# Hybrid block: feed-forward layers, state-space scan, windowed attention and gated merge

A Trainium2 kernel in Tile, and a series of changes to it. Each change is traced through the code, then its result is given.

The kernel keeps its activation as eight row blocks of two 512-column halves and runs feed-forward, state-space, attention, merge and projection parts on one core. The operands of `passes` and `scores` are split into an F32R `hi` and a residue `lo`, and `passes` sums three products per term in one PSUM bank. In `attend`, 64 (head, chunk) items move through `scores`, `soften`, `normalise`, `turn` and `values` at staggered iterations n, while `fill` steps generators that issue the matmuls for further queries and keys, for `glu` and for the first merge products. DRAM scratch (`sd`, `ya`, `gs`) carries intermediate halves; `fetch` and `fetched` bring those of `sd` and `ya` back as `hi` and `lo` tiles, and `load` in `merge` brings back those of `gs`. Tagged slots (48 in `b`, eight in `ps`, four in `st`) and tracked dependences order the engines.

## The inputs

The reference program's inputs, by name, type and shape:

~~~text
x: float32 [1, 1024, 1024]
ffn1_norm: float32 [1, 1024]
ffn1_w_gate: float32 [1, 1024, 2816]
ffn1_w_up: float32 [1, 1024, 2816]
ffn1_w_down: float32 [1, 2816, 1024]
mix_norm: float32 [1, 1024]
w_in: float32 [1, 1024, 4096]
ssm_a_re_fwd: float32 [1, 32, 64]
ssm_a_im_fwd: float32 [1, 32, 64]
ssm_log_dt_fwd: float32 [1, 32]
ssm_b_re_fwd: float32 [1, 32, 64, 16]
ssm_b_im_fwd: float32 [1, 32, 64, 16]
ssm_c_re_fwd: float32 [1, 32, 16, 64]
ssm_c_im_fwd: float32 [1, 32, 16, 64]
ssm_a_re_bwd: float32 [1, 32, 64]
ssm_a_im_bwd: float32 [1, 32, 64]
ssm_log_dt_bwd: float32 [1, 32]
ssm_b_re_bwd: float32 [1, 32, 64, 16]
ssm_b_im_bwd: float32 [1, 32, 64, 16]
ssm_c_re_bwd: float32 [1, 32, 16, 64]
ssm_c_im_bwd: float32 [1, 32, 16, 64]
ssm_d: float32 [1, 512]
ssm_w_glu: float32 [1, 512, 512]
ssm_b_glu: float32 [1, 512]
att_rpb: float32 [1, 8, 15, 31]
w_branch_ssm: float32 [1, 512, 1024]
w_branch_att: float32 [1, 512, 1024]
w_out: float32 [1, 1024, 1024]
ffn2_norm: float32 [1, 1024]
ffn2_w_gate: float32 [1, 1024, 2816]
ffn2_w_up: float32 [1, 1024, 2816]
ffn2_w_down: float32 [1, 2816, 1024]
final_norm: float32 [1024]
~~~

## The kernel

This version passes the check below. Parts that the changes do not touch are left out, as marked.

~~~python
import itertools
import math
import concourse.bass as bass
import concourse.tile as tile
from concourse import mybir
F32 = mybir.dt.float32
F32R = mybir.dt.float32r
I32 = mybir.dt.int32
AF = mybir.ActivationFunctionType
ALU = mybir.AluOpType
PSUM = bass.MemoryType.PSUM
DRAM = bass.MemoryType.DRAM
P = 128
KD = 8
NT = 1024
HALF = 512
NF = 22
BLOCKS = [1, 3, 3, 3, 3, 3, 3, 3]
EPS = 1e-6
BIG = 1e30
G1, GM, G2, GF, DS, BG = 0, 8, 16, 24, 32, 36
NVEC = 40
NG = 32
NB = 16
RL = 240
PACE = 6
LAG = 4
FILL = (24, 3, 3)
FETCH = 36
GLU = 43
LATE = 58
GELU = (12, 8)
LEAD = (40,110)
def hs(half):
    return slice(half * HALF, half * HALF + HALF)
class Weights:
    def __init__(self, nc, pool):
        self.nc, self.pool = nc, pool
        self.units, self.loaded, self.split, self.at = [], 0, 0, 0
        self.raw, self.parts = {}, {}
    def plan(self, src):
        self.units.append(src)
    def load(self, upto):
        while self.loaded < min(upto, len(self.units)):
            src = self.units[self.loaded]
            n = src.shape[1]
            raw = self.pool.tile([P, 1024], F32, tag="wr", name="wr", bufs=3)
            self.nc.sync.dma_start(out=raw[:, :n], in_=src)
            self.raw[self.loaded] = (raw, n)
            self.loaded += 1
    def _split(self, upto):
        nc = self.nc
        while self.split < min(upto, len(self.units)):
            self.load(self.split + 1)
            raw, n = self.raw.pop(self.split)
            hi = self.pool.tile([P, 1024], F32R, tag="wh", name="wh", bufs=4)
            lo = self.pool.tile([P, 1024], F32R, tag="wl", name="wl", bufs=4)
            nc.scalar.copy(hi[:, :n], raw[:, :n])
            nc.vector.tensor_tensor(out=lo[:, :n], in0=raw[:, :n], in1=hi[:, :n].bitcast(F32), op=ALU.subtract)
            self.parts[self.split] = (hi, lo)
            self.split += 1
            self.load(self.split + 3)
    def next(self, ahead=2):
        self._split(self.at + 1 + ahead)
        got = self.parts.pop(self.at)
        self.at += 1
        return got
class Body:
    def __init__(self, nc, tc, a, out, dbg=None):
        self.nc, self.tc, self.a, self.out, self.dbg = nc, tc, a, out, dbg or {}
    def mm(self, out, lhsT, rhs, start=True, stop=True):
        self.nc.tensor.matmul(out, lhsT, rhs, start=start, stop=stop)
    def bank(self, name="ps"):
        return self.psum.tile([P, HALF], F32, tag="ps", name=name, bufs=8)
    def pair(self, dt, name, pool=None, tag="b"):
        pool = pool or self.big
        return [pool.tile([P, HALF], dt, tag=tag, name=f"{name}{i}") for i in (0, 1)]
    def square_add(self, st, h, eng=None):
        nc = self.nc
        if "acc" not in st:
            st["acc"] = self.const.tile([P, HALF], F32, tag="acc", name="acc", bufs=2)
            nc.scalar.activation(out=st["acc"], in_=h, func=AF.Square)
        else:
            sq = self.const.tile([P, HALF], F32, tag="sq", name="sq", bufs=2)
            nc.scalar.activation(out=sq, in_=h, func=AF.Square)
            (eng or nc.gpsimd).tensor_tensor(out=st["acc"], in0=st["acc"], in1=sq, op=ALU.add)
    def rsqrt(self, y, ps, t, m):
        nc = self.nc
        nc.scalar.activation(out=t, in_=ps, func=AF.Sqrt, bias=self.eps[:, 0:1])
        nc.vector.tensor_scalar(out=m, in0=ps, scalar1=EPS, scalar2=None, op0=ALU.add)
        nc.vector.reciprocal(y, t)
        nc.vector.tensor_tensor(out=t, in0=y, in1=y, op=ALU.mult)
        nc.vector.scalar_tensor_tensor(out=t, in0=t, scalar=-0.5, in1=m, op0=ALU.mult, op1=ALU.mult)
        nc.vector.scalar_tensor_tensor(out=y, in0=t, scalar=1.5, in1=y, op0=ALU.add, op1=ALU.mult)
    def rstd(self, st, half, then=None):
        nc = self.nc
        ps = self.bank()
        for t in range(4):
            self.mm(ps[:, 2 * t : 2 * t + 2], st["acc"][:, t * P : t * P + P], self.ones[:, 0:2])
        new = lambda n: self.const.tile([P, 8], F32, tag=n, name=n, bufs=2)
        y = self.rt[half] = new("rt")
        self.rsqrt(y, ps[:, 0:8], new("rtt"), new("rtm"))
        diag = self.const.tile([P, HALF], F32, tag="sq", name="diag", bufs=2)
# ... lines 104 to 108 left out
        def spread():
            ps = self.bank()
            self.mm(ps, self.ones, diag)
            self.rs[half] = self.const.tile([P, HALF], F32, tag="rs", name="rs", bufs=2)
            nc.scalar.copy(self.rs[half], ps)
            if then:
                then()
        self.defer(1, spread)
    def enter(self, h, k, half, gcol, u, pool, tag):
        nc = self.nc
        n = 16 if tag == "act" else None
        hi = pool.tile([P, HALF], F32R, tag=tag, name="uh", bufs=n)
        lo = pool.tile([P, HALF], F32R, tag=tag, name="ul", bufs=n)
        g = self.vecs[:, gcol + k : gcol + k + 1]
        nc.scalar.activation(out=hi, in_=h[k][half], func=AF.Copy, scale=g)
        nc.vector.scalar_tensor_tensor(
            out=lo, in0=h[k][half], scalar=g, in1=hi.bitcast(F32), op0=ALU.mult, op1=ALU.subtract
        )
        u[0][k][half], u[1][k][half] = hi, lo
    def new_u(self):
        return [[None, None] for _ in range(KD)], [[None, None] for _ in range(KD)]
    def defer(self, n, fn):
        self.later.append([n, fn])
    def poke(self):
        for item in list(self.later):
            item[0] -= 1
            if item[0] <= 0:
                self.later.remove(item)
                item[1]()
    def split(self, hi, lo, x):
        self.nc.scalar.copy(hi, x)
        self.nc.vector.tensor_tensor(out=lo, in0=x, in1=hi.bitcast(F32), op=ALU.subtract)
    def normed(self, h, gcol, u, place):
        sts = [{}, {}]
        def parts(d, half):
            self.enter(h, d, half, gcol, u, *place[half])
        def done(d, half):
            if half == 0 and d:
                parts(d - 1, 0)
            self.square_add(sts[half], h[d][half])
            if d == KD - 1:
                if half == 0:
                    parts(d, 0)
                else:
                    for k in range(KD):
                        parts(k, 1)
                self.defer(2, lambda: self.rstd(sts[half], half))
        done.sts = sts
        return done
    def passes(self, banks, w, cols, xh, xl, ks, halves=(0, 1), first=True, last=True):
        wh, wl = w
        n = len(ks)
        for part, xs in ((wh, (xh, xl)), (wl, (xh,))):
            for i, k in enumerate(ks):
                for j, x in enumerate(xs):
                    for half in halves:
                        st = first and part is wh and i == 0 and j == 0
                        sp = last and part is wl and i == n - 1
                        self.mm(banks[half], part[:, cols(i)], x[k][half], st, sp)
                        yield
    def run(self, gen):
        for _ in gen:
            pass
# ... lines 172 to 184 left out
    def ffn(self, h, uh, ul, done, side, fresh=False):
# ... lines 186 to 188 left out
        def evac(f, gate, up, half):
            sg = self.tmp.tile([P, HALF], F32, tag="t1", name="sg", bufs=2)
            a = self.tmp.tile([P, HALF], F32, tag="t2", name="a", bufs=2)
            nc.vector.tensor_tensor(out=sg, in0=gate, in1=self.rs[half], op=ALU.mult)
            nc.scalar.activation(out=sg, in_=sg, func=AF.Silu)
            nc.vector.tensor_tensor(out=a, in0=up, in1=self.rs[half], op=ALU.mult)
            nc.vector.tensor_tensor(out=a, in0=a, in1=sg, op=ALU.mult)
            self.split(tile_f[f][0][half], tile_f[f][1][half], a)
        held, ended = [], []
        def settle():
            while held:
                evac(*held.pop(0))
# ... lines 201 to 261 left out
    def ssm_params(self, pool, keep):
        nc = self.nc
        raw = pool.tile([P, 3, NG], F32, name="sraw")
# ... lines 265 to 267 left out
        def new():
            count[0] += 1
            return pool.tile([P, NG], F32, tag="sp", name=f"sp{count[0]}", bufs=14)
        def tt(x, y, op, out=None):
            out = new() if out is None else out
            nc.vector.tensor_tensor(out=out, in0=x, in1=y, op=op)
            return out
        def ts(x, s1, op0, s2=None, op1=None, out=None):
            out = new() if out is None else out
            if op1 is None:
                nc.vector.tensor_scalar(out=out, in0=x, scalar1=s1, scalar2=None, op0=op0)
            else:
                nc.vector.tensor_scalar(out=out, in0=x, scalar1=s1, scalar2=s2, op0=op0, op1=op1)
            return out
        def stt(x, s, y, op0, op1, out=None):
            out = new() if out is None else out
            nc.vector.scalar_tensor_tensor(out=out, in0=x, scalar=s, in1=y, op0=op0, op1=op1)
            return out
        MAGIC = 12582912.0
        def nearest(x, scale):
            n = ts(x, scale, ALU.mult, MAGIC, ALU.add)
            return ts(n, MAGIC, ALU.subtract, out=n)
        def exp(x):
# ... lines 291 to 302 left out
            e = pool.tile([P, NG], I32, tag="se", name="se", bufs=1)
# ... lines 304 to 345 left out
        L = pool.tile([P, 2, 9, NG], F32, name="lpow")
        def cmul(o, x, y, n):
            t = pool.tile([P, 4, NG], F32, tag="sc", name="sc", bufs=2)
            u = pool.tile([P, 4, NG], F32, tag="sc", name="sc", bufs=2)
            t, u = t[:, :n], u[:, :n]
            tt(x[0], y[0], ALU.mult, out=t)
            tt(x[1], y[1], ALU.mult, out=u)
            tt(t, u, ALU.subtract, out=o[0])
            tt(x[0], y[1], ALU.mult, out=t)
            tt(x[1], y[0], ALU.mult, out=u)
            tt(t, u, ALU.add, out=o[1])
        def lam(k, n=1):
            return (L[:, 0, k : k + n, :], L[:, 1, k : k + n, :])
        def wide(k, n):
            return tuple(x.to_broadcast([P, n, NG]) for x in lam(k))
# ... lines 361 to 373 left out
        self.f = keep.tile([P, 2, NG], F32, name="sf")
# ... lines 375 to 382 left out
        self.rho = keep.tile([P, NG], F32, name="rho")
# ... lines 384 to 386 left out
        self.rot = keep.tile([P, 7, 2, NG], F32, name="rot")
# ... lines 388 to 394 left out
        self.PW = keep.tile([P, 2, 8, NG], F32, name="pw")
        self.PO = keep.tile([P, 2, 8, NG], F32, name="po")
# ... lines 397 to 402 left out
    def ssm_k0(self, q):
        nc, pool = self.nc, self.ssm
        gs = slice(8 * q, 8 * q + 8)
        bc = pool.tile([P, 8, 64], F32, name="k0bc", bufs=1)
        nc.sync.dma_start(out=bc, in_=self.a["ssm_bc"][:, gs, :])
        yield
        bb = pool.tile([P, 4, P], F32, name="k0bb", bufs=1)
        t = pool.tile([P, P], F32, tag="lt", name="k0t", bufs=1)
# ... lines 411 to 420 left out
        o = pool.tile([P, P], F32, name="k0o", bufs=1)
# ... lines 422 to 428 left out
    def bbar(self, ore, oim, bc, gs, t, eng):
        n = bc.shape[1]
        fr = self.f[:, 0, gs].unsqueeze(2).to_broadcast([P, n, 16])
        fi = self.f[:, 1, gs].unsqueeze(2).to_broadcast([P, n, 16])
        br, bi = bc[:, :, 0:16], bc[:, :, 16:32]
        m = lambda o, x, y, op: eng.tensor_tensor(out=o, in0=x, in1=y, op=op)
        m(ore, br, fr, ALU.mult)
        m(t, bi, fi, ALU.mult)
        m(ore, ore, t, ALU.subtract)
        m(oim, bi, fr, ALU.mult)
        m(t, br, fi, ALU.mult)
        m(oim, oim, t, ALU.add)
    def load_bc(self, b):
        self.bc = self.ssm.tile([P, 2, 64], F32, tag="bc", name="bc", bufs=2)
        self.nc.sync.dma_start(out=self.bc, in_=self.a["ssm_bc"][:, 2 * b : 2 * b + 2, :])
    def ssm_prep(self, b):
# ... lines 445 to 449 left out
        pad = pool.tile([P, 2, 2, 2, 16], F32, tag="pad", name="pad", bufs=1)
        bb = pool.tile([P, 2, 2, 16], F32, tag="bb", name="bb", bufs=1)
        t = pool.tile([P, 2, 16], F32, tag="bt", name="bt", bufs=1)
# ... lines 453 to 458 left out
        nci = pool.tile([P, 2, 16], F32, tag="nci", name="nci", bufs=1)
# ... lines 460 to 463 left out
        le = pool.tile([P, 2, 2, 8, 16], F32, tag="le", name="le", bufs=1)
        lo = pool.tile([P, 2, 2, 8, 16], F32, tag="lo", name="lo", bufs=4)
# ... lines 466 to 470 left out
        ):
            t = pool.tile([P, 2, 8, 16], F32, tag=tag, name=tag, bufs=1)
# ... lines 473 to 480 left out
    def ssm_table(self, b):
        nc, pool, st = self.nc, self.ssm, self.ss[b]
        m = lambda o, x, y, op: nc.vector.tensor_tensor(out=o, in0=x, in1=y, op=op)
        if b % 2 == 0:
            tab = self.tab = pool.tile([P, 2, 4, P], F32, tag="tab", name="tab", bufs=1)
# ... lines 486 to 488 left out
            for i in range(7):
# ... lines 490 to 492 left out
                y = pool.tile([P, 2, 4, 64], F32, tag="tb", name="ty", bufs=1)[:, :, :, 0:n]
# ... lines 494 to 499 left out
    def ssm_operands(self, b):
# ... lines 501 to 506 left out
        let = pool.tile([P, 2, 2, P], F32, tag="let", name="let", bufs=2)
# ... lines 508 to 519 left out
        o = pool.tile([32, 2, P], F32, tag="ko", name="ko", bufs=1)
# ... lines 521 to 524 left out
    def ssm_loads(self, b):
        nc, pool, st = self.nc, self.ssm, self.ss[b]
        st["m"] = pool.tile([P, 2, P], F32, tag="mm", name="sm", bufs=3)
        st["u"] = pool.tile([P, 2, P], F32, tag="su", name="su", bufs=3)
        nc.sync.dma_start(out=st["u"], in_=self.zs[b])
        for g in (0, 1):
            src = bass.AP(
                tensor=self.rows.tensor, offset=self.rows.offset + (2 * b + g) * 16 * RL, ap=[[16, 8], [RL, 16], [1, P]]
            )
            nc.sync.dma_start(out=st["m"][:, g], in_=src)
    def ssm_enter(self, b):
        nc, pool, st = self.nc, self.ssm, self.ss[b]
        ps = self.bank().rearrange("p (c g j) -> p c g j", c=2, g=2)
        for c in (0, 1):
            for g in (0, 1):
                self.mm(ps[:, c, g], st["let"][:, c, g], st["u"][:, g])
        e = pool.tile([P, 2, 2, P], F32, tag="ev", name="ev", bufs=1)
        nc.scalar.copy(e[0:64], ps[0:64])
        nc.scalar.copy(e[64:128].rearrange("p c g j -> p (c g) j"), ps[64:128].rearrange("p c g j -> p (c g) j")[:, :, ::-1])
        st["e"] = e
    def rotate(self, x, st):
        nc, pool = self.nc, self.ssm
        tab, gs = st["tab"]
        c = tab[:, 0, gs, :].rearrange("p g j -> p (g j)")
        s = tab[:, 1, gs, :].rearrange("p g j -> p (g j)")
        ta = pool.tile([P, 2, 2 * P], F32, tag="ta", name="ta", bufs=1)
        tb = pool.tile([P, 2, 2 * P], F32, tag="tb", name="tb", bufs=1)
        xx = x.rearrange("p c g j -> p c (g j)")
        nc.vector.tensor_tensor(out=ta, in0=xx, in1=c.unsqueeze(1).to_broadcast([P, 2, 2 * P]), op=ALU.mult)
        nc.vector.tensor_tensor(out=tb, in0=xx, in1=s.unsqueeze(1).to_broadcast([P, 2, 2 * P]), op=ALU.mult)
        return ta, tb
    def ssm_scan(self, b):
# ... lines 557 to 559 left out
        w = pool.tile([P, 2, 2, P], F32, tag="ev", name="ww", bufs=1)
# ... lines 561 to 581 left out
    def ssm_leave(self, b):
# ... lines 583 to 589 left out
        y = pool.tile([P, 2, P], F32, tag="sy", name="sy", bufs=1)
# ... lines 591 to 594 left out
    def ssm_steps(self):
        self.sx = self.ssm.tile([P, 2, 2, P], F32, name="sx", bufs=1)
# ... lines 597 to 647 left out
    def ssm_inputs(self, u, pool, side):
# ... lines 649 to 651 left out
        for c in range(4):
            w = W.next()
            z = pool.tile([P, NT], F32, tag="z", name="z", bufs=2)
            zv = z.rearrange("p (s r c) -> p c s r", s=8, r=16)
            waiting = []
            for halves in ((0,), (1,)) if c == 0 else ((0, 1),):
                banks = {half: self.bank() for half in halves}
                self.run(self.passes(banks, w, col, *u, range(KD), halves))
                self.poke()
                waiting += banks.items()
            while self.later:
                self.poke()
            for half, ps in waiting:
# ... lines 665 to 676 left out
    def gates(self, u):
        nc, W = self.nc, self.W
        for c in range(16):
            w = W.next()
            banks = [self.bank(), self.bank()]
            yield from self.passes(banks, w, lambda i: slice(i * P, i * P + P), *u, range(KD))
            for half in (0, 1):
                g = self.ssm.tile([P, HALF], F32, tag="g", name="g", bufs=2)
                nc.scalar.copy(g, banks[half])
                nc.sync.dma_start(out=self.gs[c, :, hs(half)], in_=g)
    def values(self, u, V):
        nc, W = self.nc, self.W
        for half in (0, 1):
            banks = [self.bank() for _ in range(4)]
            for q in range(4):
                wh, wl = W.next()
                for part, xs in ((wh, u), (wl, u[:1])):
                    for i in (0, 1):
                        k = 2 * q + i
                        for j, x in enumerate(xs):
                            for t in range(4):
                                self.mm(
                                    banks[t], x[k][half][:, t * P : t * P + P], part[:, i * HALF : i * HALF + HALF],
                                    k == 0 and j == 0 and part is wh, k == KD - 1 and part is wl,
                                )
                                yield
            for t in range(4):
                v = self.big.tile([P, HALF], F32, tag="b", name="V")
                nc.scalar.activation(out=v, in_=banks[t], func=AF.Copy, scale=self.rt[half][:, 2 * t : 2 * t + 1])
                V.append(v)
    def heads(self, u):
        nc, W = self.nc, self.W
        box = {}
        def queries_keys(hp, own, stage):
            got = []
            for which in (0, 1):
                w = W.next()
                banks = [self.bank(), self.bank()]
                if hp == 3 and which:
                    for k in range(KD):
                        yield from self.passes(
                            banks, w, lambda i: slice(k * P, k * P + P), *u, [k], (0, 1), k == 0, k == KD - 1
                        )
                else:
                    yield from self.passes(banks, w, lambda i: slice(i * P, i * P + P), *u, range(KD))
                place = (self.big, "b", None) if own else (self.mix, "qk", 8)
                hi, lo = ([place[0].tile([P, HALF], F32R, tag=place[1], name="qk", bufs=place[2]) for _ in (0, 1)] for _ in (0, 1))
                scale = 1.0 if which else -0.125
                for half in (0, 1):
                    t = stage.tile([P, HALF], F32, tag="st", name="qt", bufs=4)
                    nc.vector.tensor_tensor(out=t, in0=banks[half], in1=self.rs[half], op=ALU.mult)
                    nc.scalar.activation(out=hi[half], in_=t, func=AF.Copy, scale=scale)
                    nc.vector.scalar_tensor_tensor(
                        out=lo[half], in0=t, scalar=scale, in1=hi[half].bitcast(F32), op0=ALU.mult, op1=ALU.subtract
                    )
                got.append((hi, lo))
            box[hp] = got
        return queries_keys, box
    def attend(self, V, queries_keys, box, y, s, at):
        nc, pool = self.nc, self.mix
        def fill(n=0):
            for _ in range(n):
                if next(filler, "end") == "end" and not jobs and not loaded:
                    next(ahead, None)
        bm = self.bm
        def window(c):
            return max(c - 1, 0), min(c + 1, 7)
        def scores(h, c):
            (qh, ql), (kh, kl) = box[h // 2]
            e = h % 2
            r = slice(64 * e, 64 * e + 64)
            lo, hi = window(c)
            ps = self.bank()
            q = slice((c % 4) * P, (c % 4) * P + P)
            runs = []
            for half in (0, 1):
                a, b = max(lo, 4 * half), min(hi, 4 * half + 3)
                if a <= b:
                    runs.append((half, a, b))
            for half, a, b in runs:
                o = ps[:, (a - lo) * P : (b - lo + 1) * P]
                kk = slice((a - 4 * half) * P, (b - 4 * half + 1) * P)
                for i, (x, y) in enumerate(((qh, kh), (ql, kh), (qh, kl))):
                    self.mm(o, x[c // 4][r, q], y[half][r, kk], i == 0, i == 2)
            return ps
        def soften(h, c, ps):
            lo, hi = window(c)
            n = (hi - lo + 1) * P
            t = bm[h][0 if 0 < c < 7 else 1]
            f0 = P if c == 0 else 0
            s = pool.tile([P, 384], F32, tag="s", name="s", bufs=LAG + 2)
            sm = pool.tile([P, 4], F32, tag="sm", name="sm", bufs=LAG + 2)
            nc.vector.tensor_tensor_reduce(
                out=s[:, :n], in0=ps[:, :n], in1=t[:, f0 : f0 + n], scale=1.0, scalar=3.0e38,
                op0=ALU.add, op1=ALU.min, accum_out=sm[:, 0:1],
            )
            nc.scalar.activation(
                out=s[:, :n], in_=s[:, :n], func=AF.Exp, bias=sm[:, 0:1], scale=-1.0, accum_out=sm[:, 1:2]
            )
            return s, sm
        def normalise(c, got):
            s, sm = got
            lo, hi = window(c)
            n = (hi - lo + 1) * P
            nc.vector.reciprocal(sm[:, 2:3], sm[:, 1:2])
            nc.vector.tensor_scalar(out=s[:, :n], in0=s[:, :n], scalar1=sm[:, 2:3], scalar2=None, op0=ALU.mult)
            return s
        def turn(c, s):
            lo, hi = window(c)
            n = hi - lo + 1
            ps = self.bank()
            for i in range(n):
                nc.tensor.transpose(ps[:, i * P : i * P + P], s[:, i * P : i * P + P], self.ident)
            pt = pool.tile([P, 384], F32, tag="pt", name="pt", bufs=4)
            nc.scalar.copy(pt[:, : n * P], ps[:, : n * P])
            return pt
        out = {}
        def values(h, c, pt):
            lo, hi = window(c)
            r = slice(64 * (h % 2), 64 * (h % 2) + 64)
            half = c // 4
            if c % 4 == 0:
                out["ps"] = self.bank()
            o = out["ps"][r, (c % 4) * P : (c % 4) * P + P]
            d = slice(h * 64, h * 64 + 64)
            for i in range(lo, hi + 1):
                self.mm(o, V[i][:, d], pt[:, (i - lo) * P : (i - lo + 1) * P], i == lo, i == hi)
            if c % 4 == 3 and h < 6:
                t = pool.tile([P, HALF], F32, tag="yh", name="yh", bufs=2)
                nc.vector.tensor_copy(t[r], out["ps"][r])
                nc.sync.dma_start(out=self.ya[h // 2, r, hs(half)], in_=t[r])
            elif c % 4 == 3:
                for x in at:
                    if h == 6:
                        x[3][half] = self.big.tile([P, HALF], F32R, tag="b", name="at")
                self.split(at[0][3][half][r], at[1][3][half][r], out["ps"][r])
        items = [(h, c) for h in range(8) for c in range(8)]
        jobs = [(y, self.sd, i, half, 0.5) for i in range(4) for half in (0, 1)]
        jobs += [(at, self.ya, i, half, 1.0) for i in range(3) for half in (0, 1)]
        stage, loaded = {}, []
        end = len(items)
        held, ending = [], iter(())
        filler = itertools.chain(
            *(queries_keys(hp, hp % 2 == 0, pool) for hp in (1, 2, 3)), self.glu(y, held)
        )
        ahead = self.merge_ahead(at)
        for n in range(end + LAG + 2):
            if n % 8 == 4 and n // 8 + 1 < 8:
                self.bias(n // 8 + 1)
            fill(FILL[0] if n < 1 else 0)
            if n < end:
                stage[n] = soften(*items[n], scores(*items[n]))
            if n == end - 1:
                ending = self.glu_end(y, held, s)
            if 0 <= n - 1 < end:
                stage[n - 1] = normalise(items[n - 1][1], stage[n - 1])
            for _ in range(n >= end):
                next(ending, None)
            fill(FILL[1] + (n > GLU) + (n > LATE))
            if 0 <= n - LAG < end:
                stage[n - LAG] = turn(items[n - LAG][1], stage[n - LAG])
            fill(FILL[2] + (n > LATE))
            if 0 <= n - LAG - 2 < end:
                values(*items[n - LAG - 2], stage.pop(n - LAG - 2))
            for _ in range(2 * (n >= FETCH + 2) - (n > GLU)):
                if loaded:
                    self.fetched(loaded.pop(0))
            for _ in range(2 * (n >= FETCH) - (n > GLU)):
                if jobs and len(loaded) < 2 and (len(jobs) > 6 or n > GLU + 8 and len(jobs) > 2 or n > 57):
                    loaded.append(self.fetch(jobs.pop(0), pool))
        self.run(ahead)
        self.run(ending)
    def bias(self, h):
        nc, pool = self.nc, self.pre
        raw = pool.tile([P, 384], F32, tag="raw", name="raw", bufs=1)
        src = self.a["rpb"][h]
        nc.sync.dma_start(out=raw, in_=bass.AP(tensor=src.tensor, offset=src.offset, ap=[[1, P], [1, 384]]))
        self.bm[h] = []
        for i in (0, 1):
            t = pool.tile([P, 384], F32, tag="bm", name="bm", bufs=4)
            nc.gpsimd.tensor_tensor(out=t, in0=self.mask[:, i, :], in1=raw[:, ::-1], op=ALU.subtract)
            self.bm[h].append(t)
    def ssm_outputs(self, i):
        nc = self.nc
        y = self.tmp.tile([P, NT], F32, tag="y", name="y", bufs=2)
        nc.sync.dma_start(out=y, in_=self.ys[i * P : i * P + P])
        return y
    def gelu(self):
        nc = self.nc
        view = lambda x: x.rearrange("p (t r c) -> p c t r", t=4, r=16)
        ys, fs, qs = {}, {}, {}
        ys[0] = self.ssm_outputs(0)
        yield
        for n in range(9):
            i, j = n // 2, n % 2
            if n < 8:
                if j == 0:
                    if i < 3:
                        ys[i + 1] = self.ssm_outputs(i + 1)
                    fs[i] = [self.tmp.tile([P, HALF], F32, tag="yf", name="yf", bufs=4) for _ in (0, 1)]
                yj = ys[i][:, hs(j)]
                q = qs[n] = self.tmp.tile([P, HALF], F32, tag="gq", name="gq", bufs=2)
                nc.scalar.activation(out=q, in_=yj, func=AF.Square)
                nc.vector.tensor_scalar(out=q, in0=q, scalar1=0.044715, scalar2=1.0, op0=ALU.mult, op1=ALU.add)
                nc.vector.tensor_tensor(out=q, in0=q, in1=yj, op=ALU.mult)
            if n:
                i, j = (n - 1) // 2, (n - 1) % 2
                q, yj = qs.pop(n - 1), ys[i][:, hs(j)]
                nc.scalar.activation(out=q, in_=q, func=AF.Tanh, scale=math.sqrt(2.0 / math.pi))
                for half in (0, 1):
                    fv = fs[i][half].rearrange("p (c t r) -> p c t r", c=4, t=8)
                    c = slice(4 * half, 4 * half + 4)
                    nc.vector.scalar_tensor_tensor(
                        out=fv[:, :, 4 * j : 4 * j + 4], in0=view(q)[:, c], scalar=1.0, in1=view(yj)[:, c],
                        op0=ALU.add, op1=ALU.mult,
                    )
                if j:
                    for half in (0, 1):
                        nc.sync.dma_start(out=self.sd[i, :, hs(half)], in_=fs[i][half])
            yield
    def glu(self, y, held):
        nc, W = self.nc, self.W
        for d in range(4):
            w = W.next()
            banks = [self.bank(), self.bank()]
            yield from self.passes(banks, w, lambda i: slice(i * P, i * P + P), *y, range(4))
            for half in (0, 1):
                g = self.big.tile([P, HALF], F32, tag="b", name="gy")
                nc.scalar.activation(
                    out=g, in_=banks[half], func=AF.Identity, bias=self.vecs[:, BG + d : BG + d + 1]
                )
                held.append((d, half, g))
        for d, half, _ in held:
            t = self.big.tile([P, HALF], F32, tag="b", name="gt")
            hi, lo = (y[i][d][half].bitcast(F32) for i in (0, 1))
            nc.gpsimd.tensor_tensor(out=t, in0=hi, in1=lo, op=ALU.add)
            y[0][d][half] = t
    def glu_end(self, y, held, s):
        nc = self.nc
        def sigmoid(i):
            if i < len(held):
                nc.scalar.activation(out=held[i][2], in_=held[i][2], func=AF.Sigmoid)
        def times(i):
            if i < len(held):
                d, half, g = held[i]
                nc.vector.tensor_tensor(out=g, in0=g, in1=y[0][d][half], op=ALU.mult)
        sigmoid(0)
        sigmoid(1)
        times(0)
        for i, (d, half, g) in enumerate(held):
            sigmoid(i + 2)
            times(i + 1)
            hi, lo = (self.big.tile([P, HALF], F32R, tag="b", name="sp") for _ in (0, 1))
            self.split(hi, lo, g)
            s[0][d][half], s[1][d][half] = hi, lo
            yield
    def fetch(self, job, pool):
        t = pool.tile([P, HALF], F32, tag="st", name="ft", bufs=4)
        self.nc.sync.dma_start(out=t, in_=job[1][job[2], :, hs(job[3])])
        return job, t
    def fetched(self, got):
        (out, _, i, half, scale), t = got
        nc = self.nc
        hi, lo = (self.big.tile([P, HALF], F32R, tag="b", name="fp") for _ in (0, 1))
        nc.scalar.activation(out=hi, in_=t, func=AF.Copy, scale=scale)
        nc.vector.scalar_tensor_tensor(
            out=lo, in0=t, scalar=scale, in1=hi.bitcast(F32), op0=ALU.mult, op1=ALU.subtract
        )
        out[0][i][half], out[1][i][half] = hi, lo
    def merge_ahead(self, a):
        W = self.W
        ahead, ba = self.ahead = [W.next(), W.next(1)], {}
        for d in (0, 1):
            banks = [self.bank(), self.bank()]
            yield from self.passes(banks, ahead[d], lambda i: slice((4 + i) * P, (5 + i) * P), *a, range(3), (0, 1), True, False)
            for half in (0, 1):
                ba[d, half] = banks[half]
    def merge(self, s, a):
        nc, W = self.nc, self.W
        mh, ml, g, bs, ended = [], [], {}, {}, []
        def load():
            if loads:
                d, half = loads.pop(0)
                ready.append((d, half))
                for i in (0, 1):
                    t = self.tmp.tile([P, HALF], F32, tag="gl", name="gl", bufs=6) if d else self.big.tile(
                        [P, HALF], F32, tag="b", name="gl"
                    )
                    g[d, i, half] = t
                    nc.sync.dma_start(out=t, in_=self.gs[8 * i + d, :, hs(half)])
        def scaled(u):
            for i in (0, 1):
                t = g[u[0], i, u[1]]
                nc.vector.tensor_tensor(out=t, in0=t, in1=self.rs[u[1]], op=ALU.mult)
        def sigmoid(u):
            for i in (0, 1):
                t = g[u[0], i, u[1]]
                nc.scalar.activation(out=t, in_=t, func=AF.Sigmoid)
        def product(x, w, o, half, ks=range(4), ps=None):
            banks = {half: ps or self.bank()}
            col = lambda i: slice((o + ks[i]) * P, (o + ks[i]) * P + P)
            self.run(self.passes(banks, w, col, *x, ks, (half,), 0 in ks, 3 in ks))
            return banks[half]
        loads = [(d, half) for d in range(KD) for half in (0, 1)]
        ready = []
        for _ in range(5):
            load()
        for _ in range(4):
            scaled(ready[0])
            sigmoid(ready.pop(0))
        ahead, ba = self.ahead
        for d in (0, 1):
            for half in (0, 1):
                bs[d, half] = product(s, ahead[d], 0, half)
        W._split(W.at + 2)
        for d in range(KD):
            w = ahead.pop(0) if ahead else W.next()
            pool, tag, n = (self.big, "b", None) if d < 4 else (self.tmp, "act", 16)
            hi, lo = ([pool.tile([P, HALF], F32R, tag=tag, name="m", bufs=n) for _ in (0, 1)] for _ in (0, 1))
            for half in (0, 1):
                x, y = g.pop((d, 0, half)), g.pop((d, 1, half))
                ps = bs.pop((d, half)) if d < 2 else product(s, w, 0, half)
                nc.vector.tensor_tensor(out=x, in0=x, in1=ps, op=ALU.mult)
                ps = product(a, w, 4, half, (3,), ba.pop((d, half))) if d < 2 else product(a, w, 4, half)
                nc.vector.tensor_tensor(out=y, in0=y, in1=ps, op=ALU.mult)
                nc.gpsimd.tensor_tensor(out=x, in0=x, in1=y, op=ALU.add)
                while ended:
                    self.split(*ended.pop(0))
                ended.append((hi[half], lo[half], x))
                if d and ready:
                    scaled(ready[0])
                    sigmoid(ready.pop(0))
                if d and (d, half) > (1, 0):
                    load()
            mh.append(hi)
            ml.append(lo)
        self.split(*ended.pop(0))
        return mh, ml
    def project(self, m, h, done):
        nc, W = self.nc, self.W
        for half in (0, 1):
            for d in range(KD):
                w = W.next()
                ps = {half: self.bank()}
                self.run(self.passes(ps, w, lambda i: slice(i * P, i * P + P), *m, range(KD), (half,)))
                self.poke()
                nc.vector.tensor_tensor(out=h[d][half], in0=h[d][half], in1=ps[half], op=ALU.add)
                done(d, half)
    def build(self):
        nc, tc, a = self.nc, self.tc, self.a
        pool = lambda name, bufs=1, **kw: tc.tile_pool(name=name, bufs=bufs, **kw)
        with pool("const") as const, pool("w", 3) as wp, pool("big", 48) as big, pool("dram", space=DRAM) as dram, pool(
            "psum", 8, space=PSUM
        ) as psum, tc.manual_schedule():
            self.const, self.big, self.psum = const, big, psum
            self.later, self.rs, self.rt = [], {}, {}
            self.W = W = Weights(nc, wp)
            scratch = lambda name, shape: dram.tile(shape, F32, name=name)
# ... lines 1035 to 1046 left out
            self.vecs = const.tile([P, NVEC], F32, name="vecs")
# ... lines 1048 to 1054 left out
            self.ident = const.tile([P, P], F32, name="ident")
            nc.sync.dma_start(out=self.ident, in_=a["ident"])
            self.ones = const.tile([P, P], F32, name="ones")
            nc.vector.memset(self.ones, 1.0 / NT)
            self.eps = const.tile([P, 1], F32, name="eps")
# ... lines 1060 to 1062 left out
            with pool("ffn1", 2) as self.tmp:
                u = self.new_u()
                place = ((self.tmp, "act"), (big, "b"))
                for half in (0, 1):
                    for k in range(KD):
                        self.enter(h, k, half, G1, u, *place[half])
                        if half == 0 and k < 2:
                            W._split(k + 1)
                W._split(3)
                for half in (0, 1):
                    st = {}
                    for k in range(KD):
                        self.square_add(st, h[k][half], nc.vector if k % 3 else nc.gpsimd)
                    self.defer(6, lambda st=st, half=half: self.rstd(st, half))
                mix_done = self.normed(h, GM, um, ((big, "b"), (big, "b")))
                def done1(d, half):
                    mix_done(d, half)
                    nc.sync.dma_start(out=self.hd[d][:, hs(half)], in_=h[d][half])
                self.ffn(h, *u, done1, nothing, True)
            with pool("keep") as keep:
                with pool("sp") as sp:
                    g = self.ssm_params(sp, keep)
                    self.ssm_inputs(um, sp, lambda: (next(g, None), next(g, None), next(g, None)))
                    self.run(g)
                with pool("ssm") as self.ssm:
                    self.ss = {}
                    g = self.ssm_steps()
                    V = []
                    rest = itertools.chain(self.gates(um), self.values(um, V))
                    for n, _ in enumerate(rest):
                        if n % PACE == 0 and not LEAD[0] < n < LEAD[1] and next(g, "end") == "end":
                            break
                    self.run(g)
            yp, s, at = (([[None, None] for _ in range(4)], [[None, None] for _ in range(4)]) for _ in (0, 1, 2))
            with pool("pre") as self.pre:
                self.bm = {}
                self.mask = self.pre.tile([P, 2, 384], F32, name="mask")
# ... lines 1100 to 1121 left out
                def finish(half):
                    for k in range(KD):
                        t = h[k][half]
                        eng = nc.vector if half and k % 3 < 2 else nc.gpsimd
                        eng.tensor_tensor(out=t, in0=t, in1=self.rs[half], op=ALU.mult)
                        nc.sync.dma_start(out=self.out[k][:, hs(half)], in_=t)
                def done2(d, half):
                    t = h[d][half]
                    self.square_add(sts[half], t, nc.vector if half else nc.gpsimd)
                    nc.scalar.activation(out=t, in_=t, func=AF.Copy, scale=self.vecs[:, GF + d : GF + d + 1])
                    if d == KD - 1:
                        self.defer(1, lambda: self.rstd(sts[half], half, lambda: finish(half)))
# ... lines 1134 to 1140 left out
    def tiles(w, n=P):
        k, m = w.shape
        return c(w.reshape(k // P, P, m // n, n).transpose(2, 1, 0, 3).reshape(m // n, P, k // P * n))
# ... lines 1144 to 1182 left out
def program(nc, arrays):
    a = {
        n: nc.dram_tensor(f"in_{n}", v.shape, mybir.dt.from_np(v.dtype), kind="ExternalInput").ap()
        for n, v in arrays.items()
    }
    out = nc.dram_tensor("out", (KD, P, NT), F32, kind="ExternalOutput").ap()
    with tile.TileContext(nc) as tc:
        Body(nc, tc, a, out).build()
def kernel(**inputs):
    import numpy as np
    import concourse.bacc as bacc
    from concourse.bass_utils import run_bass_kernel_spmd
    arrays = layout(inputs)
    nc = bacc.Bacc("TRN2", target_bir_lowering=False, num_devices=1)
    program(nc, arrays)
    r = run_bass_kernel_spmd(nc, [{f"in_{n}": v for n, v in arrays.items()}], core_ids=[0])
    y = np.asarray(r.results[0]["out"]).reshape(1024, 64, 16).transpose(2, 1, 0).reshape(1, 1024, 1024)
    return np.ascontiguousarray(y)
~~~

## The check

Each version is built for the chip and then run in the instruction-level simulator with its race detector on. The run must end, and the outputs must be finite and agree with the reference within bounds. A version can fail by a data race (a PSUM bank conflict among them), a semaphore race, a deadlock, NaN or inf, wrong values, a read of memory that it has not written, or a refusal by the build. The simulator fills memory that was never written with NaN and refuses most reads of bytes that still belong to an earlier tile. Tile gives a tile its slot at its first write; tiles of one tag take their slots in the order in which the code first writes them, while other ready work may be reordered; a deadlock over slots is found when the kernel is built.

## Change 1, to the kernel above

~~~diff
--- before.py
+++ after.py
@@ -839,10 +839,10 @@
             if 0 <= n - LAG - 2 < end:
                 values(*items[n - LAG - 2], stage.pop(n - LAG - 2))
             for _ in range(2 * (n >= FETCH + 2) - (n > GLU)):
-                if loaded:
+                if loaded and (len(jobs) != 4 or n > LATE):
                     self.fetched(loaded.pop(0))
             for _ in range(2 * (n >= FETCH) - (n > GLU)):
-                if jobs and len(loaded) < 2 and (len(jobs) > 6 or n > GLU + 8 and len(jobs) > 2 or n > 57):
+                if jobs and len(loaded) < 2:
                     loaded.append(self.fetch(jobs.pop(0), pool))
         self.run(ahead)
         self.run(ending)
~~~

The change lets `fetch` run whenever `loaded` has fewer than two entries, and holds `fetched` back while `jobs` has four entries until `n` passes `LATE`. Two things are to be checked: whether the four `st` slots serve the later `qt` tiles while `ft` tiles wait in `loaded`, and whether every `ya` block is stored by `values` before its fetch and reaches `at` before `merge_ahead` reads it.

`st` has `bufs=4` and serves `qt` and `ft`. Calls on `filler` number 30 + 6n after iteration n up to 43, where the 288 matmuls of `queries_keys` end. The eight `y` jobs leave `loaded` in pairs at n = 38 to 41. At n = 41 two `ya[0]` tiles are fetched, `jobs` falls to four, and they wait until n = 59 and 60. The only later `qt` tiles are the two of call 289, at n = 44. They take the other two slots and are freed by their own activation and `scalar_tensor_tensor`, so four slots suffice.

`values` handles item (h, c) at n = 8h + c + 6 and, for h below 6, stores when `c % 4 == 3`. The halves of `ya[0]` are complete at n = 17 and 21, of `ya[1]` at 33 and 37, of `ya[2]` at 49 and 53. Their fetches fall at n = 41, then 59 and 60, then 61 and 62, each behind its store. `fetched` fills `at` at n = 59 to 64. `next(ahead, None)` requires `not jobs and not loaded`, first true in `fill` at n = 65, so `merge_ahead` reads finished entries.

Verdict: it passes the check.

Result: the version passed the check.

## Change 2, on top of change 1

~~~diff
--- before.py
+++ after.py
@@ -736,8 +736,8 @@
         nc, pool = self.nc, self.mix
         def fill(n=0):
             for _ in range(n):
-                if next(filler, "end") == "end" and not jobs and not loaded:
-                    next(ahead, None)
+                if next(filler, "end") == "end":
+                    return
         bm = self.bm
         def window(c):
             return max(c - 1, 0), min(c + 1, 7)
@@ -817,9 +817,8 @@
         end = len(items)
         held, ending = [], iter(())
         filler = itertools.chain(
-            *(queries_keys(hp, hp % 2 == 0, pool) for hp in (1, 2, 3)), self.glu(y, held)
+            *(queries_keys(hp, hp % 2 == 0, pool) for hp in (1, 2, 3)), self.glu(y, held), self.merge_ahead(at)
         )
-        ahead = self.merge_ahead(at)
         for n in range(end + LAG + 2):
             if n % 8 == 4 and n // 8 + 1 < 8:
                 self.bias(n // 8 + 1)
@@ -827,24 +826,24 @@
             if n < end:
                 stage[n] = soften(*items[n], scores(*items[n]))
             if n == end - 1:
-                ending = self.glu_end(y, held, s)
+                ending = self.glu_end(held, s)
             if 0 <= n - 1 < end:
                 stage[n - 1] = normalise(items[n - 1][1], stage[n - 1])
-            for _ in range(n >= end):
+            if n >= end:
                 next(ending, None)
-            fill(FILL[1] + (n > GLU) + (n > LATE))
+            fill(FILL[1] + (n > GLU))
             if 0 <= n - LAG < end:
                 stage[n - LAG] = turn(items[n - LAG][1], stage[n - LAG])
-            fill(FILL[2] + (n > LATE))
+            fill(FILL[2])
             if 0 <= n - LAG - 2 < end:
                 values(*items[n - LAG - 2], stage.pop(n - LAG - 2))
-            for _ in range(2 * (n >= FETCH + 2) - (n > GLU)):
+            for _ in range((n >= FETCH + 2) + (n < GLU)):
                 if loaded and (len(jobs) != 4 or n > LATE):
                     self.fetched(loaded.pop(0))
-            for _ in range(2 * (n >= FETCH) - (n > GLU)):
+            for _ in range((n >= FETCH) + (n < GLU)):
                 if jobs and len(loaded) < 2:
                     loaded.append(self.fetch(jobs.pop(0), pool))
-        self.run(ahead)
+        self.run(filler)
         self.run(ending)
     def bias(self, h):
         nc, pool = self.nc, self.pre
@@ -901,33 +900,23 @@
             banks = [self.bank(), self.bank()]
             yield from self.passes(banks, w, lambda i: slice(i * P, i * P + P), *y, range(4))
             for half in (0, 1):
-                g = self.big.tile([P, HALF], F32, tag="b", name="gy")
+                t, g = (self.big.tile([P, HALF], F32, tag="b", name="gy") for _ in (0, 1))
                 nc.scalar.activation(
                     out=g, in_=banks[half], func=AF.Identity, bias=self.vecs[:, BG + d : BG + d + 1]
                 )
-                held.append((d, half, g))
-        for d, half, _ in held:
-            t = self.big.tile([P, HALF], F32, tag="b", name="gt")
-            hi, lo = (y[i][d][half].bitcast(F32) for i in (0, 1))
-            nc.gpsimd.tensor_tensor(out=t, in0=hi, in1=lo, op=ALU.add)
-            y[0][d][half] = t
-    def glu_end(self, y, held, s):
+                nc.gpsimd.tensor_tensor(
+                    out=t, in0=y[0][d][half].bitcast(F32), in1=y[1][d][half].bitcast(F32), op=ALU.add
+                )
+                held.append((d, half, g, t))
+    def glu_end(self, held, s):
         nc = self.nc
-        def sigmoid(i):
-            if i < len(held):
-                nc.scalar.activation(out=held[i][2], in_=held[i][2], func=AF.Sigmoid)
-        def times(i):
-            if i < len(held):
-                d, half, g = held[i]
-                nc.vector.tensor_tensor(out=g, in0=g, in1=y[0][d][half], op=ALU.mult)
-        sigmoid(0)
-        sigmoid(1)
-        times(0)
-        for i, (d, half, g) in enumerate(held):
-            sigmoid(i + 2)
-            times(i + 1)
+        for _, _, g, _ in held:
+            nc.scalar.activation(out=g, in_=g, func=AF.Sigmoid)
+        yield
+        for d, half, g, t in held:
+            nc.vector.tensor_tensor(out=t, in0=t, in1=g, op=ALU.mult)
             hi, lo = (self.big.tile([P, HALF], F32R, tag="b", name="sp") for _ in (0, 1))
-            self.split(hi, lo, g)
+            self.split(hi, lo, t)
             s[0][d][half], s[1][d][half] = hi, lo
             yield
     def fetch(self, job, pool):
@@ -953,7 +942,7 @@
                 ba[d, half] = banks[half]
     def merge(self, s, a):
         nc, W = self.nc, self.W
-        mh, ml, g, bs, ended = [], [], {}, {}, []
+        mh, ml, g, bs = [], [], {}, {}
         def load():
             if loads:
                 d, half = loads.pop(0)
@@ -988,7 +977,6 @@
         for d in (0, 1):
             for half in (0, 1):
                 bs[d, half] = product(s, ahead[d], 0, half)
-        W._split(W.at + 2)
         for d in range(KD):
             w = ahead.pop(0) if ahead else W.next()
             pool, tag, n = (self.big, "b", None) if d < 4 else (self.tmp, "act", 16)
@@ -1000,17 +988,16 @@
                 ps = product(a, w, 4, half, (3,), ba.pop((d, half))) if d < 2 else product(a, w, 4, half)
                 nc.vector.tensor_tensor(out=y, in0=y, in1=ps, op=ALU.mult)
                 nc.gpsimd.tensor_tensor(out=x, in0=x, in1=y, op=ALU.add)
-                while ended:
-                    self.split(*ended.pop(0))
-                ended.append((hi[half], lo[half], x))
-                if d and ready:
-                    scaled(ready[0])
-                    sigmoid(ready.pop(0))
-                if d and (d, half) > (1, 0):
+                u = ready.pop(0) if d and ready else None
+                if u:
+                    scaled(u)
+                self.split(hi[half], lo[half], x)
+                if u:
+                    sigmoid(u)
+                if d:
                     load()
             mh.append(hi)
             ml.append(lo)
-        self.split(*ended.pop(0))
         return mh, ml
     def project(self, m, h, done):
         nc, W = self.nc, self.W
~~~

The change chains `merge_ahead` onto `filler`, sets new per-iteration counts for `fetch` and `fetched`, forms the hi-plus-lo sum inside `glu`, and splits each product in `merge` at once. Two things are to be checked: whether tag `b` has a slot for each tile that `fetched` writes at its place in code order, and whether `values` stores each `ya` block before `fetch` reads it.

Tag `b` has 48 slots. `um` holds 32, `V` eight, and head pair 0's queries and keys, eight, since even pairs get `own` (`hp % 2 == 0`; the call for pair 0 is not printed). Below n = 36 `(n >= FETCH) + (n < GLU)` is 1, as is the count for `fetched`, so the first `fp` comes at n = 1 and finds 48 of 48 held.

Even if freed, after the `scores` of n = 15, pair 0's eight would serve only four jobs. The fifth `fp` pair needs `um`, which `queries_keys` reads until matmul 288 at n = 43. Pair 3's banks come, in tag `ps`, after the bank of `scores(2, 0)` at n = 16. That call reads `box[1]`, whose keys need the `qt` tiles of n = 12. In tag `st` these stand behind the fifth to eighth `ft`, which fill all four slots and are freed only by their `fp` pairs. The circle closes and the build stops.

`values` stores the first half of `ya[0]` at n = 9 and 17, yet job nine fetches it at n = 8. That second fault, a read of unwritten data, would show in a run, which the deadlock in the build precludes.

Verdict: it deadlocks.

Result: the version deadlocked.

~~~text
DeadlockException: Deadlock detected!
Tile fp_9077 (needed by I-9079, InstActivation from kernel.py::930) is waiting for a slot of tag 'b' of pool 'big' (bufs=48); all of that tag's slots are held by V_8626, V_8628, V_8630, V_8632, V_8822, V_8824, V_8826, V_8828, qk_8929, qk_8930, qk_8931, qk_8932, qk_8997, qk_8998, qk_8999, qk_9000, uh_4541, uh_4577, uh_4585, uh_4621, uh_4629, uh_4665, uh_4673, uh_4680, uh_4844, uh_4848, uh_4852, uh_4856, uh_4860, uh_4864, uh_4868, uh_4872, ul_4542, ul_4578, ul_4586, ul_4622, ul_4630, ul_4666, ul_4674, ul_4681, ul_4845, ul_4849, ul_4853, ul_4857, ul_4861, ul_4865, ul_4869, ul_4873.
[cut]
~~~

## Change 3, on top of change 1

~~~diff
--- before.py
+++ after.py
@@ -827,10 +827,10 @@
             if n < end:
                 stage[n] = soften(*items[n], scores(*items[n]))
             if n == end - 1:
-                ending = self.glu_end(y, held, s)
+                ending = self.glu_end(held, s)
             if 0 <= n - 1 < end:
                 stage[n - 1] = normalise(items[n - 1][1], stage[n - 1])
-            for _ in range(n >= end):
+            if n >= end:
                 next(ending, None)
             fill(FILL[1] + (n > GLU) + (n > LATE))
             if 0 <= n - LAG < end:
@@ -901,33 +901,23 @@
             banks = [self.bank(), self.bank()]
             yield from self.passes(banks, w, lambda i: slice(i * P, i * P + P), *y, range(4))
             for half in (0, 1):
-                g = self.big.tile([P, HALF], F32, tag="b", name="gy")
+                t, g = (self.big.tile([P, HALF], F32, tag="b", name="gy") for _ in (0, 1))
                 nc.scalar.activation(
                     out=g, in_=banks[half], func=AF.Identity, bias=self.vecs[:, BG + d : BG + d + 1]
                 )
-                held.append((d, half, g))
-        for d, half, _ in held:
-            t = self.big.tile([P, HALF], F32, tag="b", name="gt")
-            hi, lo = (y[i][d][half].bitcast(F32) for i in (0, 1))
-            nc.gpsimd.tensor_tensor(out=t, in0=hi, in1=lo, op=ALU.add)
-            y[0][d][half] = t
-    def glu_end(self, y, held, s):
+                nc.gpsimd.tensor_tensor(
+                    out=t, in0=y[0][d][half].bitcast(F32), in1=y[1][d][half].bitcast(F32), op=ALU.add
+                )
+                held.append((d, half, g, t))
+    def glu_end(self, held, s):
         nc = self.nc
-        def sigmoid(i):
-            if i < len(held):
-                nc.scalar.activation(out=held[i][2], in_=held[i][2], func=AF.Sigmoid)
-        def times(i):
-            if i < len(held):
-                d, half, g = held[i]
-                nc.vector.tensor_tensor(out=g, in0=g, in1=y[0][d][half], op=ALU.mult)
-        sigmoid(0)
-        sigmoid(1)
-        times(0)
-        for i, (d, half, g) in enumerate(held):
-            sigmoid(i + 2)
-            times(i + 1)
+        for _, _, g, _ in held:
+            nc.scalar.activation(out=g, in_=g, func=AF.Sigmoid)
+        yield
+        for d, half, g, t in held:
+            nc.vector.tensor_tensor(out=t, in0=t, in1=g, op=ALU.mult)
             hi, lo = (self.big.tile([P, HALF], F32R, tag="b", name="sp") for _ in (0, 1))
-            self.split(hi, lo, g)
+            self.split(hi, lo, t)
             s[0][d][half], s[1][d][half] = hi, lo
             yield
     def fetch(self, job, pool):
@@ -953,7 +943,7 @@
                 ba[d, half] = banks[half]
     def merge(self, s, a):
         nc, W = self.nc, self.W
-        mh, ml, g, bs, ended = [], [], {}, {}, []
+        mh, ml, g, bs = [], [], {}, {}
         def load():
             if loads:
                 d, half = loads.pop(0)
@@ -988,7 +978,6 @@
         for d in (0, 1):
             for half in (0, 1):
                 bs[d, half] = product(s, ahead[d], 0, half)
-        W._split(W.at + 2)
         for d in range(KD):
             w = ahead.pop(0) if ahead else W.next()
             pool, tag, n = (self.big, "b", None) if d < 4 else (self.tmp, "act", 16)
@@ -1000,17 +989,16 @@
                 ps = product(a, w, 4, half, (3,), ba.pop((d, half))) if d < 2 else product(a, w, 4, half)
                 nc.vector.tensor_tensor(out=y, in0=y, in1=ps, op=ALU.mult)
                 nc.gpsimd.tensor_tensor(out=x, in0=x, in1=y, op=ALU.add)
-                while ended:
-                    self.split(*ended.pop(0))
-                ended.append((hi[half], lo[half], x))
-                if d and ready:
-                    scaled(ready[0])
-                    sigmoid(ready.pop(0))
-                if d and (d, half) > (1, 0):
+                u = ready.pop(0) if d and ready else None
+                if u:
+                    scaled(u)
+                self.split(hi[half], lo[half], x)
+                if u:
+                    sigmoid(u)
+                if d:
                     load()
             mh.append(hi)
             ml.append(lo)
-        self.split(*ended.pop(0))
         return mh, ml
     def project(self, m, h, done):
         nc, W = self.nc, self.W
~~~

The change forms the hi-plus-lo sum in `glu` beside each gate tile, runs all sigmoids first in `glu_end`, and makes `merge` split each product at once and load from `d` equal to 1. Two things are to be checked: whether tag `b` has slots for the sixteen `gy` tiles where `glu` writes them, and whether a `gl` slot is released before each `load` in `merge` needs it.

`queries_keys` issues its last of 288 matmuls at n = 43, which frees the 32 `um` tiles. Seven calls per iteration follow, so `glu` writes four `gy` tiles at each of n = 47, 50, 54 and 57. At n = 47 tag `b` holds eight `V`, sixteen `y`, at most eight of pair 2's queries and keys, and four `gy`: 36 of 48. Pair 2 ends with `scores` at n = 47, so n = 57 has 8 + 16 + 16 and two `at` tiles from `values`: 42. Then `y` is freed, and the other fourteen `at` tiles bring the total to 40. Each `glu_end` step adds two `sp` and frees one `t` and one `g`.

`gl` has six slots, filled before the loop by units (1, 0), (1, 1) and (2, 0), two tiles each. At (1, 0) the GpSimd add is the last reader of `y`, and `self.split(hi[half], lo[half], x)` the last of `x`. Both precede `load()`, so (2, 1) takes their two slots. Every later step likewise frees two before taking two, and `scaled` and `sigmoid` treat each unit two steps ahead of its use.

Verdict: it passes the check.

Result: the version passed the check.

## Change 4, to the kernel above

~~~diff
--- before.py
+++ after.py
@@ -919,7 +919,7 @@
         def times(i):
             if i < len(held):
                 d, half, g = held[i]
-                nc.vector.tensor_tensor(out=g, in0=g, in1=y[0][d][half], op=ALU.mult)
+                nc.vector.tensor_tensor(out=g, in0=g, in1=y[1][d][half].bitcast(F32), op=ALU.mult)
         sigmoid(0)
         sigmoid(1)
         times(0)
@@ -953,7 +953,7 @@
                 ba[d, half] = banks[half]
     def merge(self, s, a):
         nc, W = self.nc, self.W
-        mh, ml, g, bs, ended = [], [], {}, {}, []
+        mh, ml, g, bs = [], [], {}, {}
         def load():
             if loads:
                 d, half = loads.pop(0)
@@ -1000,17 +1000,16 @@
                 ps = product(a, w, 4, half, (3,), ba.pop((d, half))) if d < 2 else product(a, w, 4, half)
                 nc.vector.tensor_tensor(out=y, in0=y, in1=ps, op=ALU.mult)
                 nc.gpsimd.tensor_tensor(out=x, in0=x, in1=y, op=ALU.add)
-                while ended:
-                    self.split(*ended.pop(0))
-                ended.append((hi[half], lo[half], x))
-                if d and ready:
-                    scaled(ready[0])
-                    sigmoid(ready.pop(0))
-                if d and (d, half) > (1, 0):
+                u = ready.pop(0) if d and ready else None
+                if u:
+                    scaled(u)
+                self.split(hi[half], lo[half], x)
+                if u:
+                    sigmoid(u)
+                if d:
                     load()
             mh.append(hi)
             ml.append(lo)
-        self.split(*ended.pop(0))
         return mh, ml
     def project(self, m, h, done):
         nc, W = self.nc, self.W
~~~

The change makes `times` in `glu_end` multiply by `y[1][d][half]` instead of `y[0][d][half]`, and makes `merge` split each product at once and load from `d` equal to 1. Two things are to be checked: whether a `gl` slot is released before each `load` in `merge` needs it, and whether `y[1][d][half]` holds the full value that the gate must multiply when `times` reads it.

`gl` has six slots, and a `load` with `d` of 1 or more takes two. The five loads before the loop put (0, 0) and (0, 1) in tag `b` and fill `gl` with (1, 0), (1, 1) and (2, 0). At step (1, 0) the GpSimd add reads `y` for the last time, and `self.split(hi[half], lo[half], x)` reads `x` for the last time, both ahead of `load()`. Unit (2, 1) gets those two slots, and each later step frees two before it takes two. This place holds.

`fetched` builds `y` from `t`: `hi` is the scaled copy in F32R, and `lo` is scaled `t` minus `hi`, only the residue that `hi` lost. The closing loop of `glu` adds the two and assigns `y[0][d][half] = t`. It reads `y[1][d][half]` but does not write it, so that entry stays `lo`.

`times` now forms `g` times that residue. The shapes agree and the data was written, so nothing is refused, and the sum in `t` has no reader. `split` passes the product into `s`, so `merge` receives a state-space branch without its main part. The output is finite and wrong.

Verdict: it gives wrong values.

Result: the version gave wrong values.

~~~text
output 0 (1, 1024, 1024): relative error 1.432e-01 (under 2e-2 is asked for); farthest at (0, 539, 610): -324.4781494140625 for -190.12283325195312
~~~

## Change 5, on top of change 3

~~~diff
--- before.py
+++ after.py
@@ -27,8 +27,6 @@
 LAG = 4
 FILL = (24, 3, 3)
 FETCH = 36
-GLU = 43
-LATE = 58
 GELU = (12, 8)
 LEAD = (40,110)
 def hs(half):
@@ -736,8 +734,8 @@
         nc, pool = self.nc, self.mix
         def fill(n=0):
             for _ in range(n):
-                if next(filler, "end") == "end" and not jobs and not loaded:
-                    next(ahead, None)
+                if next(filler, "end") == "end":
+                    return
         bm = self.bm
         def window(c):
             return max(c - 1, 0), min(c + 1, 7)
@@ -816,10 +814,7 @@
         stage, loaded = {}, []
         end = len(items)
         held, ending = [], iter(())
-        filler = itertools.chain(
-            *(queries_keys(hp, hp % 2 == 0, pool) for hp in (1, 2, 3)), self.glu(y, held)
-        )
-        ahead = self.merge_ahead(at)
+        filler = itertools.chain(*(queries_keys(hp, hp % 2 == 0, pool) for hp in (1, 2, 3)), self.glu(y, held))
         for n in range(end + LAG + 2):
             if n % 8 == 4 and n // 8 + 1 < 8:
                 self.bias(n // 8 + 1)
@@ -828,24 +823,28 @@
                 stage[n] = soften(*items[n], scores(*items[n]))
             if n == end - 1:
                 ending = self.glu_end(held, s)
+                self.run(filler)
             if 0 <= n - 1 < end:
                 stage[n - 1] = normalise(items[n - 1][1], stage[n - 1])
             if n >= end:
                 next(ending, None)
-            fill(FILL[1] + (n > GLU) + (n > LATE))
+            fill(FILL[1])
             if 0 <= n - LAG < end:
                 stage[n - LAG] = turn(items[n - LAG][1], stage[n - LAG])
-            fill(FILL[2] + (n > LATE))
+            fill(FILL[2])
             if 0 <= n - LAG - 2 < end:
                 values(*items[n - LAG - 2], stage.pop(n - LAG - 2))
-            for _ in range(2 * (n >= FETCH + 2) - (n > GLU)):
-                if loaded and (len(jobs) != 4 or n > LATE):
+            if n >= FETCH:
+                if loaded and n > FETCH + 1 and (len(jobs) < 4 or len(jobs) > 4 or n > 61):
                     self.fetched(loaded.pop(0))
-            for _ in range(2 * (n >= FETCH) - (n > GLU)):
                 if jobs and len(loaded) < 2:
                     loaded.append(self.fetch(jobs.pop(0), pool))
-        self.run(ahead)
         self.run(ending)
+        while jobs or loaded:
+            if loaded:
+                self.fetched(loaded.pop(0))
+            if jobs:
+                loaded.append(self.fetch(jobs.pop(0), pool))
     def bias(self, h):
         nc, pool = self.nc, self.pre
         raw = pool.tile([P, 384], F32, tag="raw", name="raw", bufs=1)
@@ -933,17 +932,9 @@
             out=lo, in0=t, scalar=scale, in1=hi.bitcast(F32), op0=ALU.mult, op1=ALU.subtract
         )
         out[0][i][half], out[1][i][half] = hi, lo
-    def merge_ahead(self, a):
-        W = self.W
-        ahead, ba = self.ahead = [W.next(), W.next(1)], {}
-        for d in (0, 1):
-            banks = [self.bank(), self.bank()]
-            yield from self.passes(banks, ahead[d], lambda i: slice((4 + i) * P, (5 + i) * P), *a, range(3), (0, 1), True, False)
-            for half in (0, 1):
-                ba[d, half] = banks[half]
     def merge(self, s, a):
         nc, W = self.nc, self.W
-        mh, ml, g, bs = [], [], {}, {}
+        mh, ml, g, bs, ba = [], [], {}, {}, {}
         def load():
             if loads:
                 d, half = loads.pop(0)
@@ -974,7 +965,10 @@
         for _ in range(4):
             scaled(ready[0])
             sigmoid(ready.pop(0))
-        ahead, ba = self.ahead
+        ahead = [W.next(), W.next(1)]
+        for d in (0, 1):
+            for half in (0, 1):
+                ba[d, half] = product(a, ahead[d], 4, half, (0, 1, 2))
         for d in (0, 1):
             for half in (0, 1):
                 bs[d, half] = product(s, ahead[d], 0, half)
~~~

The change removes `merge_ahead`, computes its partial products inside `merge`, handles at most one `fetch` and one `fetched` per iteration, and drains the remaining jobs after the loop. Two things are to be checked: whether `fetched` fills every entry of `y` before `glu` reads it, and whether the `ba` and `bs` banks fit in the eight `ps` slots with their partial sums intact until the closing pass.

Calls on `filler` number 30 + 6n after iteration n, so `queries_keys` spends its 288 by n = 43 and `glu` opens with call 289 at n = 44. `fetch` takes one job per iteration from n = 36, and `fetched` handles the eight `y` jobs at n = 38 to 45. `glu` reads k = 0 and 1 at n = 44, k = 1 and 2 at n = 45, and k = 3 first with call 301 at n = 46. The k = 2 jobs finish at n = 42 and 43, the k = 3 jobs at n = 44 and 45, so every entry is filled when read.

`merge` opens four `ba` and four `bs` banks, exactly the eight of `ps`. No further bank is asked for before `d` is 2, when all eight have been popped and read. Each `ba` group starts with k = 0 to 2, and the closing pass has `ks` of `(3,)`, so `0 in ks` is false and it carries no start. By the Trainium skill's PSUM page, a start clears written bits in its own bank only, and a matmul without one adds where bits are set. Each `ba` owns a bank, so its partial sum survives.

Verdict: it passes the check.

Result: the version passed the check.

## Change 6, on top of change 3

~~~diff
--- before.py
+++ after.py
@@ -832,19 +832,19 @@
                 stage[n - 1] = normalise(items[n - 1][1], stage[n - 1])
             if n >= end:
                 next(ending, None)
-            fill(FILL[1] + (n > GLU) + (n > LATE))
+            fill(FILL[1] + (n > GLU))
             if 0 <= n - LAG < end:
                 stage[n - LAG] = turn(items[n - LAG][1], stage[n - LAG])
-            fill(FILL[2] + (n > LATE))
+            fill(FILL[2])
             if 0 <= n - LAG - 2 < end:
                 values(*items[n - LAG - 2], stage.pop(n - LAG - 2))
-            for _ in range(2 * (n >= FETCH + 2) - (n > GLU)):
+            for _ in range((n >= FETCH + 2) + (n < GLU)):
                 if loaded and (len(jobs) != 4 or n > LATE):
                     self.fetched(loaded.pop(0))
-            for _ in range(2 * (n >= FETCH) - (n > GLU)):
+            for _ in range((n >= FETCH) + (n < GLU)):
                 if jobs and len(loaded) < 2:
                     loaded.append(self.fetch(jobs.pop(0), pool))
-        self.run(ahead)
+        self.run(filler)
         self.run(ending)
     def bias(self, h):
         nc, pool = self.nc, self.pre
~~~

The change sets new per-iteration counts for `fill`, `fetch` and `fetched`, with terms in `n < GLU`, and runs `filler` instead of `ahead` after the loop. Two things are to be checked: whether `values` stores each `ya` block before `fetch` reads it, and whether tag `b` has a slot for each tile that `fetched` writes at its place in code order.

`values` handles item (h, c) at n = 8h + c + 6, so the first half of `ya[0]` is stored at n = 9 for head 0 and n = 17 for head 1. With `(n >= FETCH) + (n < GLU)` equal to 1 below n = 36, one job is fetched per iteration from n = 0, and job nine reads that half at n = 8. This read of unwritten data is a fault, but it would appear in a run; the build comes first.

`fetched` writes its first `fp` pair at n = 1. Tag `b` then has 32 `um`, eight `V` and, since even pairs get `own` (`hp % 2 == 0`; the call for pair 0 is not printed), eight queries and keys of head pair 0: 48 of 48. Pair 0's slots, even if freed after the `scores` of n = 15, would cover four jobs. The fifth `fp` pair waits for `um`, which pair 3's matmuls read last. Their banks follow that of `scores(2, 0)`, n = 16, in tag `ps`. That call waits for the keys in `box[1]`, hence for the `qt` tiles of n = 12. Four `ft` tiles, the fifth to eighth, occupy all of `st` ahead of those, each waiting for its own `fp` pair. Nothing in this ring can move, so the build deadlocks.

Verdict: it deadlocks.

Result: the version deadlocked.

~~~text
DeadlockException: Deadlock detected!
Tile fp_9077 (needed by I-9079, InstActivation from kernel.py::931) is waiting for a slot of tag 'b' of pool 'big' (bufs=48); all of that tag's slots are held by V_8626, V_8628, V_8630, V_8632, V_8822, V_8824, V_8826, V_8828, qk_8929, qk_8930, qk_8931, qk_8932, qk_8997, qk_8998, qk_8999, qk_9000, uh_4541, uh_4577, uh_4585, uh_4621, uh_4629, uh_4665, uh_4673, uh_4680, uh_4844, uh_4848, uh_4852, uh_4856, uh_4860, uh_4864, uh_4868, uh_4872, ul_4542, ul_4578, ul_4586, ul_4622, ul_4630, ul_4666, ul_4674, ul_4681, ul_4845, ul_4849, ul_4853, ul_4857, ul_4861, ul_4865, ul_4869, ul_4873.
[cut]
~~~
